# A change to a kernel

A Trainium2 kernel in Tile for eight cores. Each change is traced through the code before it is run; then its result is given, and at the end why.

## The inputs

From the reference program:

~~~python
D_MODEL = 1024
BATCH = 1
SEQ = 256
DEPTH = 1
RET_HEADS = 4
RET_QK_DIM = 64
RET_V_DIM = 128
RET_CHUNK = 128
RET_WIDTH = RET_HEADS * RET_V_DIM
MOBA_HEADS = 8
MOBA_HEAD_DIM = 64
MOBA_WIDTH = MOBA_HEADS * MOBA_HEAD_DIM
MOBA_BLOCK = 256
MOBA_TOPK = 3
MOBA_QBLOCK = 64
REL_BUCKETS = 32
REL_MAX_DIST = 128
D_FF = -(-8 * D_MODEL // (3 * 256)) * 256
MIX_WIDTH = RET_WIDTH + MOBA_WIDTH
IN_COLS = 2 * RET_HEADS * RET_QK_DIM + 2 * RET_WIDTH + 3 * MOBA_WIDTH
EPS = 1e-6
ROPE_BASE = 10000.0
kernel_name = "hybrid_retention_moba_sandwich_block"
_drawn_inputs = setup_float32
def setup_float32(seed: int = 0) -> dict:
    key = jax.random.key(0)
    ks = jax.random.split(key, 12)
    f32 = jnp.float32
    def w(k, shape, fan_in):
        return jax.random.normal(k, shape, f32) * fan_in ** -0.5
    def gain(k):
        return 1.0 + 0.02 * jax.random.normal(k, (DEPTH, D_MODEL), f32)
    return {
        "x": jax.random.normal(ks[0], (BATCH, SEQ, D_MODEL), f32),
        "w_in": w(ks[1], (DEPTH, D_MODEL, IN_COLS), D_MODEL),
        "w_out": w(ks[2], (DEPTH, MIX_WIDTH, D_MODEL), MIX_WIDTH),
        "pre_mix_norm": gain(ks[3]),
        "post_mix_norm": gain(ks[4]),
        "pre_ffn_norm": gain(ks[5]),
        "post_ffn_norm": gain(ks[6]),
        "rel_bias": 0.5 * jax.random.normal(ks[7], (REL_BUCKETS, MOBA_HEADS), f32),
        "w_gate": w(ks[8], (DEPTH, D_MODEL, D_FF), D_MODEL),
        "w_up": w(ks[9], (DEPTH, D_MODEL, D_FF), D_MODEL),
        "w_down": w(ks[10], (DEPTH, D_FF, D_MODEL), D_FF),
    }
def setup_float32(seed=0):
    import zlib
    import numpy as np
    out = dict(_drawn_inputs(seed))
    spreads = {}
    factors = {'post_mix_norm': 3.484, 'pre_ffn_norm': 3.235, 'post_ffn_norm': 4.753}
    for name, (base, spread) in spreads.items():
        noise = np.random.default_rng([zlib.crc32(name.encode()), seed]).standard_normal(out[name].shape)
        drawn = base * np.exp(spread * noise) if base else spread * noise
        out[name] = __import__('jax').numpy.asarray(drawn.astype(out[name].dtype))
    for name, factor in factors.items():
        out[name] = (out[name] * factor).astype(out[name].dtype)
    return out
def setup_inputs():
    return {k: jnp.asarray(v).astype(jnp.bfloat16) for k, v in setup_float32(0).items()}
~~~

## The kernel

This version passes the check below.

~~~python
import math
import numpy as np
import ml_dtypes
import concourse.bass as bass
from concourse import mybir
from concourse.libnrt import PhysicalAddress, get_dma_mask_from_physical, logical_to_physical_core_id
BF = mybir.dt.bfloat16
F32 = mybir.dt.float32
ACTF = mybir.ActivationFunctionType
ALU = mybir.AluOpType
AX = mybir.AxisListType
ENG = mybir.EngineType
EPS = 1e-6
def input_shard_spec():
    c8 = ("core_a", "core_b", "hbm")
    return {
        "w_gate": (None, None, c8),
        "w_up": (None, None, c8),
        "w_down": (None, c8, None),
    }
def _consts():
    bf = ml_dtypes.bfloat16
    p = np.arange(128)
    half = 32
    inv = 10000.0 ** (-np.arange(half, dtype=np.float64) / half)
    pos = np.arange(256, dtype=np.float64)
    ang = pos[None, :] * inv[:, None]
    c, s = np.cos(ang), np.sin(ang)
    cos = np.concatenate([c, c, c / 8, c / 8], 0)
    sin = np.concatenate([s, -s, s / 8, -s / 8], 0)
    lg = np.log1p(-np.exp(np.linspace(math.log(1 / 32), math.log(1 / 512), 4)))
    ret = np.zeros((4, 128, 512), np.float32)
    for h in range(4):
        dq = np.exp((pos - 128) * lg[h])
        d = np.concatenate([np.tile(dq, (64, 1)), np.tile(1.0 / dq, (64, 1))], 0)
        ret[h] = np.concatenate([cos * d, sin * d], 1)
    n = 255 - np.arange(384)
    nn = np.maximum(n, 0)
    nf = np.maximum(nn, 1).astype(np.float32)
    large = 16 + (np.log(nf / np.float32(16)) / np.float32(math.log(128 / 16)) * np.float32(16)).astype(np.int32)
    large = np.minimum(large, 31)
    buck = np.where(nn < 16, nn, large)
    hot = np.zeros((33, 384), np.float32)
    m = np.arange(384)
    hot[buck, m] = np.where(n >= 0, 1.0, 0.0)
    hot[32, m] = np.where(n >= 0, 0.0, -1e30)
    sel = np.zeros((4, 192), np.float32)
    sel[p // 32, p] = 1.0
    sel[p[0:64] % 4, 128 + p[0:64]] = 1.0
    return sel.astype(bf), ret.astype(bf), hot.astype(bf)
def kernel(tc, ins, outs):
    nc = tc.nc
    out = outs[0]
    names = ("sel", "ret", "hot")
    C = {k: nc.inline_tensor(a, "c_" + k) for k, a in zip(names, _consts())}
    x = ins["x"][0]
    w_in = ins["w_in"][0]
    w_out = ins["w_out"][0]
    with (
        tc.sbuf_pool(name="sb", bufs=1) as sb,
        tc.tile_pool(name="ps", bufs=1, space=bass.MemoryType.PSUM) as psp,
        tc.manual_schedule(engines={ENG.PE, ENG.Activation, ENG.DVE, ENG.SP}),
    ):
        def S(name, shape, dt=BF):
            return sb.tile(shape, dt, name=name, tag=name)
        def P(name, bank, shape, dt=F32):
            return psp.tile(shape, dt, name=name, tag=f"bank{bank}")
        x_sb = S("x_sb", [128, 2, 1024])
        win = S("win", [128, 8, 384])
        ident = S("ident", [128, 128])
        anti = S("anti", [128, 128])
        bsum = S("bsum", [128, 128], F32)
        esel = S("esel", [128, 4, 64])
        sel = S("sel", [4, 192])
        bs16 = S("bs16", [64, 64], F32)
        g2 = S("g2", [64, 256])
        g4 = S("g4", [4, 3, 256])
        rtab = S("rtab", [128, 512])
        swap = S("swap", [128, 128])
        mask = S("mask", [128, 128])
        hot = S("hot", [33, 384])
        rb = S("rb", [33, 8])
        g1r = S("g1r", [8, 128])
        wout = S("wout", [128, 8, 1024])
        wgu = S("wgu", [128, 8, 704])
        wd = S("wd", [128, 3, 1024])
        xs = S("xs", [128, 256])
        gn = S("gn", [128, 2, 256])
        eps = S("eps", [128, 1], F32)
        ones = S("ones", [128, 128])
        identf = S("identf", [128, 128], F32)
        junk = S("junk", [128, 512])
        def act(out, in_, f, **k):
            return nc.scalar.activation(out, in_, f, **k)
        def rsqrt(dst, src, n, tmp):
            act(tmp, src, ACTF.Ln, scale=1.0 / n, bias=eps[0:src.shape[0], :])
            act(dst, tmp, ACTF.Exp, scale=-0.5)
        mm = nc.tensor.matmul
        jp = P("jp", 7, [128, 512])
        def warm(n, cols=256):
            for _ in range(n):
                mm(jp[:, 0:cols], lhsT=junk[:, 0:128], rhs=junk[:, 0:cols], start=True, stop=True)
        nc.vector.memset(rb[:], 1.0)
        xv = x.rearrange("(t p) f -> p t f", p=128)
        wv = w_in.rearrange("(k p) c -> p k c", p=128)
        wo = w_out.rearrange("(r p) n -> p r n", p=128)
        nc.sync.dma_start(out=x_sb[:, 0, :], in_=xv[:, 0, :])
        nc.scalar.dma_start(out=g1r[:], in_=ins["pre_mix_norm"].rearrange("o (k p) -> (o k) p", p=128))
        nc.scalar.dma_start(out=x_sb[:, 1, :], in_=xv[:, 1, :])
        nc.gpsimd.dma_start(out=hot[:], in_=C["hot"][:, :])
        nc.scalar.dma_start(out=rb[0:32, :], in_=ins["rel_bias"][:, :])
        nc.scalar.preload_act_table_set("natural_log_exp_and_others")
        for dst, base, mult, step, cmpop in ((ident, 0, 1, -1, ALU.is_equal), (identf, 0, 1, -1, ALU.is_equal),
                                             (anti, -127, 1, 1, ALU.is_equal), (mask, 0, -1, 1, ALU.is_ge)):
            nc.gpsimd.memset(dst[:], 1.0)
            nc.gpsimd.affine_select(out=dst[:], in_=dst[:], compare_op=cmpop, fill=0.0, base=base,
                                    pattern=[[step, 128]], channel_multiplier=mult)
            if dst is identf:
                nc.gpsimd.dma_start(out=sel[:], in_=C["sel"][:, :])
                for i, nm in enumerate(("post_mix_norm", "pre_ffn_norm", "post_ffn_norm")):
                    nc.gpsimd.dma_start(out=g4[:, i, :], in_=ins[nm].rearrange("o (q f) -> (o q) f", q=4))
        def hit(view, base, pattern):
            nc.gpsimd.affine_select(out=view, in_=view, compare_op=ALU.not_equal, fill=fillv, base=base,
                                    pattern=pattern, channel_multiplier=1)
        nc.gpsimd.memset(bsum[:], 0.0)
        fillv = 1.0 / 1024
        for i in range(4):
            hit(bsum[:].rearrange("p (b c) -> p b c", b=4), -32 * i, [[0, 4], [-1, 32]])
        nc.gpsimd.memset(bs16[:], 1.0 / 1024)
        for base, mult, step in ((0, 1, -4), (3, -1, 4)):
            b4 = bs16[:].rearrange("p (a q) -> p a q", q=4)
            nc.gpsimd.affine_select(out=b4, in_=b4, compare_op=ALU.is_ge, fill=0.0, base=base,
                                    pattern=[[step, 16], [0, 4]], channel_multiplier=mult)
        nc.gpsimd.memset(esel[:], 0.0)
        fillv = 1.0
        for q in range(4):
            eq = esel[:, q, :].rearrange("p (a z) -> p z a", z=4)[:, q, :]
            for i in range(8):
                hit(eq, -16 * i, [[-1, 16]])
        nc.vector.memset(junk[:], 0.0)
        nc.vector.memset(eps[:], EPS)
        nc.vector.memset(ones[:], 1.0)
        warm(6)
        sw4 = swap[:].rearrange("p (b s c) -> p b s c", b=2, s=2)
        id4 = ident[:].rearrange("p (b s c) -> p b s c", b=2, s=2)
        for i in range(2):
            nc.vector.tensor_copy(sw4[:, :, i, :], id4[:, :, 1 - i, :])
        pid = nc.partition_id()
        j4 = pid % 4
        mixT = S("mixT", [128, 8, 32])
        mf = mixT[:].rearrange("p s f -> p (s f)")
        def own(arm):
            pick = S(f"pick{arm}", [128, 32])
            nc.vector.tensor_copy(pick[:], ident[:, bass.ds(j4 * 32, 32)])
            xsp = P(f"xsp{arm}", 2, [128, 256])
            def go():
                for q in range(4):
                    mm(xsp[32 * q:32 * q + 32, :], lhsT=pick[:], rhs=x_sb[:, arm, 256 * q:256 * q + 256],
                       start=True, stop=True)
                return lambda: nc.vector.tensor_copy(xs[:], xsp[:])
            return go
        def front(arm, mid=None, bve=None):
            def N(s):
                return f"{s}_{arm}"
            ss = S(N("ss"), [128, 2], F32)
            sq = S(N("sq"), [128, 1024])
            lr = S(N("lr"), [128, 2], F32)
            r1 = S(N("r1"), [128, 2], F32)
            warm(5)
            hT = S(N("hT"), [128, 8, 256])
            xt = [P(N(f"xt{i}"), (4, 5, 3, 6)[i], [128, 2, 256], BF) for i in range(4)]
            g1 = S(N("g1"), [128, 8], F32)
            def xT(t, ks):
                for k in ks:
                    nc.tensor.transpose(xt[k // 2][:, k % 2, t * 128:t * 128 + 128],
                                        x_sb[:, t, k * 128:k * 128 + 128], ident[:])
            xT(0, range(8))
            g1p = P(N("g1p"), 2, [128, 8], BF)
            nc.tensor.transpose(g1p[:], g1r[:], ident[0:8, 0:8])
            nc.vector.tensor_copy(g1[:], g1p[:])
            xT(1, range(4))
            if arm == 1:
                mid()
            xT(1, range(4, 8))
            for t in range(2):
                act(sq[:], x_sb[:, t, :], ACTF.Square, accum_out=ss[:, t:t + 1])
            if arm == 1:
                bve()
            for k in (0, 1, 2, 3, 4, 5, 7, 6):
                if k < 6 + arm:
                    nc.vector.tensor_scalar(hT[:, k, :], xt[k // 2][:, k % 2, :], g1[:, k:k + 1], None, ALU.mult)
                else:
                    act(hT[:, k, :], xt[k // 2][:, k % 2, :], ACTF.Copy, scale=g1[:, k:k + 1])
            rsqrt(r1[:], ss[:], 1024, lr[:])
            A = P(N("A"), 0, [128, 256])
            B = P(N("B"), 1, [128, 256])
            V = [P(N(f"V{t}"), 2 * (1 - t), [128, 128]) for t in range(2)] if arm == 0 else P(N("V"), 2, [128, 2, 128])
            rbp = P(N("rbp"), 3, [128, 256])
            rbc = S(N("rbc"), [128, 256], F32)
            oA, oB, oV = (0, 256, 128) if arm == 0 else (0, 128, 256)
            def pA(T, o, kk):
                for k in range(kk, kk + 4):
                    mm(T[:], lhsT=win[:, k, o:o + 128], rhs=hT[:, k, :], start=k == 0, stop=k == 7)
            def pV(kk):
                for k in range(kk, kk + 4):
                    for t in range(2):
                        mm(V[t][:] if arm == 0 else V[:, t, :], lhsT=hT[:, k, t * 128:t * 128 + 128],
                           rhs=win[:, k, oV:oV + 128], start=k == 0 and t * arm == 0, stop=k == 7 and (t == 1 or arm == 0))
            def pR():
                for t in range(2):
                    rt = r1[:, t:t + 1]
                    mm(rbp[:, t * 128:t * 128 + 128],
                       lhsT=bass.AP(tensor=rt.tensor, offset=rt.offset, ap=[rt.ap[0], [0, 128]]),
                       rhs=identf[:], start=True, stop=True)
                act(rbc[:], rbp[:], ACTF.Copy)
            v = S(N("v"), [128, 2, 128])
            def vevac():
                act(v[:, 0, :], V[0][:], ACTF.Copy, scale=r1[:, 0:1])
                nc.vector.tensor_scalar(v[:, 1, :], V[1][:], r1[:, 1:2], None, ALU.mult)
            pA(A, oA, 0)
            if arm == 0:
                pA(A, oA, 4)
                pR()
            else:
                pA(B, oB, 0)
                pA(A, oA, 4)
                pR()
                pA(B, oB, 4)
            return (A, B, V, rbc, v, vevac, r1, lambda: pA(B, oB, 0), lambda: pA(B, oB, 4),
                    lambda: pV(0), lambda: pV(4))
        with tc.If(pid < 4) as cmp:
            for o, c in ((0, 0), (64, 256)):
                nc.sync.dma_start(out=win[:, :, o:o + 64], in_=wv[:, :, bass.ds(j4 * 64 + c, 64)])
            nc.sync.dma_start(out=rtab[:], in_=C["ret"][bass.ds(j4, 1), :, :].rearrange("o p f -> (o p) f"))
            for o, c in ((256, 1024), (128, 512)):
                for kk in (0, 4):
                    nc.sync.dma_start(out=win[:, kk:kk + 4, o:o + 128],
                                      in_=wv[:, kk:kk + 4, bass.ds(j4 * 128 + c, 128)])
            A, B, V, rbc, v, vevac, r1, B0, B4, V0, V4 = front(0)
            ab = S("ab", [128, 2, 256])
            for i in range(2):
                nc.vector.tensor_tensor(ab[:, i, :], A[:], rtab[:, i * 256:i * 256 + 256], ALU.mult)
            B0()
            qk = [P(f"qk{i}", 4 + i, [64, 256]) for i in range(2)]
            for i in range(2):
                mm(qk[i][:], lhsT=ident[:, i * 64:i * 64 + 64], rhs=ab[:, 0, :], start=True, stop=False)
            for i in range(2):
                mm(qk[i][:], lhsT=swap[:, i * 64:i * 64 + 64], rhs=ab[:, 1, :], start=False, stop=True)
            B4()
            V0()
            qs = S("qs", [64, 256])
            ks = S("ks", [64, 256])
            nc.vector.tensor_tensor(qs[:], qk[0][:], rbc[0:64, :], ALU.mult)
            act(ks[:], qk[1][:], ACTF.Copy)
            gr = S("gr", [128, 256], F32)
            nc.vector.tensor_tensor(gr[:], B[:], rbc[:], ALU.mult)
            eg = S("eg", [128, 256], F32)
            grc = S("grc", [128, 256], F32)
            nc.vector.tensor_scalar(grc[:], gr[:], -40.0, None, ALU.max)
            std = P("std", 6, [128, 2, 128])
            sto = P("sto", 3, [128, 128])
            mm(std[:, 0, :], lhsT=ks[:, 0:128], rhs=qs[:, 0:128], start=True, stop=False)
            mm(std[:, 1, :], lhsT=ks[:, 128:256], rhs=qs[:, 128:256], start=False, stop=True)
            mm(sto[:], lhsT=ks[:, 0:128], rhs=qs[:, 128:256], start=True, stop=True)
            V4()
            sd = S("sd", [128, 2, 128])
            so = S("so", [128, 128])
            for t in range(2):
                nc.vector.scalar_tensor_tensor(sd[:, t, :], std[:, t, :], r1[:, t:t + 1], mask[:], ALU.mult, ALU.mult)
            act(so[:], sto[:], ACTF.Copy, scale=r1[:, 0:1])
            act(eg[:], grc[:], ACTF.Exp, scale=-1.0)
            vevac()
            act(eg[:], eg[:], ACTF.Ln, bias=1.0)
            orp = [P(f"orp{t}", 4 + t, [128, 128]) for t in range(2)]
            mm(orp[0][:], lhsT=v[:, 0, :], rhs=sd[:, 0, :], start=True, stop=True)
            mm(orp[1][:], lhsT=v[:, 0, :], rhs=so[:], start=True, stop=False)
            mm(orp[1][:], lhsT=v[:, 1, :], rhs=sd[:, 1, :], start=False, stop=True)
            osq = S("osq", [128, 2, 128])
            ssp = [P(f"ssp{t}", 1 + 2 * t, [128, 128]) for t in range(2)]
            og = S("og", [128, 256], F32)
            lro = S("lro", [128, 256], F32)
            rro = S("rro", [128, 256], F32)
            cols = [slice(128 * t, 128 * t + 128) for t in range(2)]
            gox = own(0)
            for t in range(2):
                act(osq[:, t, :], orp[t][:], ACTF.Square)
                mm(ssp[t][:], lhsT=ones[:], rhs=osq[:, t, :], start=True, stop=True)
                nc.vector.tensor_tensor(og[:, cols[t]], gr[:, cols[t]], orp[t][:], ALU.mult)
            gox = gox()
            warm(7)
            act(eg[:], eg[:], ACTF.Exp, scale=-1.0)
            for t in range(2):
                act(lro[:, cols[t]], ssp[t][:], ACTF.Ln, scale=1.0 / 128, bias=eps[:])
            nc.vector.tensor_tensor(og[:], og[:], eg[:], ALU.mult)
            for t in range(2):
                act(rro[:, cols[t]], lro[:, cols[t]], ACTF.Exp, scale=-0.5)
                nc.vector.tensor_tensor(mf[:, cols[t]], og[:, cols[t]], rro[:, cols[t]], ALU.mult)
            gox()
        with cmp.Else():
            for kk in (0, 4):
                for g in range(2):
                    nc.sync.dma_start(out=win[:, kk:kk + 4, 128 * g:128 * g + 128],
                                      in_=wv[:, kk:kk + 4, bass.ds(j4 * 128 + 1536 + 512 * g, 128)])
            def vload(kk):
                nc.sync.dma_start(out=win[:, kk:kk + 4, 256:384],
                                  in_=wv[:, kk:kk + 4, bass.ds(j4 * 128 + 2560, 128)])
            vload(0)
            vload(4)
            bias = S("bias", [128, 2, 256])
            bv = S("bv", [2, 384])
            bvp = P("bvp", 2, [2, 384])
            def mid():
                mm(bvp[:], lhsT=rb[:, bass.ds(j4 * 2, 2)], rhs=hot[:], start=True, stop=True)
            def bve():
                act(bv[:], bvp[:], ACTF.Copy)
                for h in range(2):
                    b = bv[h:h + 1, 0:256]
                    nc.sync.dma_start(out=bias[:, h, :], in_=bass.AP(
                        tensor=b.tensor, offset=b.offset, ap=[b.ap[0], [1, 128], [1, 256]]))
            A, B, V, rbc, v, vevac, r1, B0, B4, V0, V4 = front(1, mid, bve)
            V0()
            mq = S("mq", [128, 256])
            mk = S("mk", [128, 256])
            nc.vector.scalar_tensor_tensor(mq[:], A[:], 0.125, rbc[:], ALU.mult, ALU.mult)
            nc.vector.tensor_tensor(mk[:], B[:], rbc[:], ALU.mult)
            seg = [(h, t) for h in range(2) for t in range(2)]
            sc = [P(f"sc{i}", 3 + i, [128, 128 + 128 * t]) for i, (h, t) in enumerate(seg)]
            for i, (h, t) in enumerate(seg):
                mm(sc[i][:], lhsT=mq[64 * h:64 * h + 64, t * 128:t * 128 + 128],
                   rhs=mk[64 * h:64 * h + 64, 0:128 + 128 * t], start=True, stop=False)
            for i, (h, t) in enumerate(seg):
                mm(sc[i][:], lhsT=anti[:], rhs=bias[:, h, 128 - 128 * t:256], start=False, stop=True)
            V4()
            nmx = S("nmx", [128, 4], F32)
            sm = S("sm", [128, 4], F32)
            rs = S("rs", [128, 4], F32)
            pr = [S(f"pr{i}", [128, 128 + 128 * t]) for i, (h, t) in enumerate(seg)]
            pt = [S(f"pt{i}", [128, 128 + 128 * t]) for i, (h, t) in enumerate(seg)]
            ptp = [P(f"ptp{i}", (0, 1, 3, 4)[i], [128, 128 + 128 * t], BF) for i, (h, t) in enumerate(seg)]
            rsp = P("rsp", 5, [128, 256])
            rsb = S("rsb", [128, 256], F32)
            om = P("om", 6, [128, 256])
            for i in range(4):
                nc.vector.tensor_reduce(nmx[:, i:i + 1], sc[i][:], AX.X, ALU.max, negate=True)
                act(pr[i][:], sc[i][:], ACTF.Exp, bias=nmx[:, i:i + 1], accum_out=sm[:, i:i + 1])
            def trans(i):
                for o in range(0, 128 + 128 * (i % 2), 128):
                    nc.tensor.transpose(ptp[i][:, o:o + 128], pr[i][:, o:o + 128], ident[:])
            def omul(h):
                rows = slice(64 * h, 64 * h + 64)
                a, b = pt[2 * h], pt[2 * h + 1]
                mm(om[rows, 0:128], lhsT=v[:, 0, rows], rhs=a[:], start=True, stop=False)
                mm(om[rows, 128:256], lhsT=v[:, 0, rows], rhs=b[:, 0:128], start=False, stop=False)
                mm(om[rows, 128:256], lhsT=v[:, 1, rows], rhs=b[:, 128:256], start=False, stop=True)
            def ptc(i):
                nc.vector.tensor_copy(pt[i][:], ptp[i][:])
            for i in range(4):
                trans(i)
            ptc(0)
            for t in range(2):
                nc.vector.tensor_scalar(v[:, t, :], V[:, t, :], r1[:, t:t + 1], None, ALU.mult)
            ptc(1)
            ptc(2)
            nc.vector.reciprocal(rs[:], sm[:])
            ptc(3)
            omul(0)
            gox = own(1)
            for t in range(2):
                for h in range(2):
                    rt = rs[:, 2 * h + t:2 * h + t + 1]
                    mm(rsp[64 * h:64 * h + 64, t * 128:t * 128 + 128],
                       lhsT=bass.AP(tensor=rt.tensor, offset=rt.offset, ap=[rt.ap[0], [0, 64]]),
                       rhs=identf[:], start=True, stop=True)
            act(rsb[:], rsp[:], ACTF.Copy)
            omul(1)
            gox = gox()
            nc.vector.tensor_tensor(mf, om[:], rsb[:], ALU.mult)
            gox()
        def wo_load(a, b):
            nc.sync.dma_start(out=wout[:, a:b, :], in_=wo[:, a:b, :])
        wo_load(0, 2)
        wo_load(2, 4)
        wo_load(4, 6)
        wo_load(6, 8)
        wgv = ins["w_gate"][0].rearrange("(k two p) c -> two p k c", p=128, two=2)
        wuv = ins["w_up"][0].rearrange("(k two p) c -> two p k c", p=128, two=2)
        nc.vector.memset(wgu[0:1, :, 0:1], 0.0)
        nc.vector.memset(wgu[0:1, :, 384:385], 0.0)
        for h in range(2):
            nc.sync.dma_start(out=wgu[:, h::2, 0:352], in_=wgv[h])
            nc.sync.dma_start(out=wgu[:, h::2, 384:704], in_=wuv[h, :, :, 0:320])
        e1 = S("e1", [128, 8, 32])
        h2s = [S(f"h2s{h}", [128, 128]) for h in range(2)]
        E2 = ((0, 0, 1), (0, 1, 2), (0, 2, 4), (1, 0, 4))
        e2 = [S(f"e2_{i}", [128, 8, 32 * (b - a)]) for i, (h, a, b) in enumerate(E2)]
        E3 = ((0, 0, 96), (0, 96, 192), (0, 192, 256), (1, 0, 64), (1, 64, 128), (1, 128, 192), (1, 192, 256))
        fs = [S(f"fs{i}", [128, 4, b - a]) for i, (t, a, b) in enumerate(E3)]
        e3 = [S(f"e3_{i}", [128, 4, b - a]) for i, (t, a, b) in enumerate(E3)]
        fin = [S(f"fin{t}", [64, 256]) for t in range(2)]
        E4 = ((0, 0), (0, 1), (1, 0), (1, 1))
        e4 = [S(f"e4_{i}", [32, 8, 256]) for i in range(4)]
        for e in e4:
            nc.gpsimd.memset(e[:], 0.0)
        st = S("st", [128, 3, 4], F32)
        er = S("er", [128, 8, 32], F32)
        ng = 1 + len(E2) + len(E3) + len(E4) + 1
        with tc.collective(replica_groups=[list(range(8))],
                           shared_outs=[e1[:], er[:], *[e[:] for e in e2], *[e[:] for e in e3], *[e[:] for e in e4]], sems=ng) as cc:
            inc = cc.remote_dma_broadcast_einops(e1[:], mixT[:], remote_sem=cc.sems[0],
                                                 rearrange="R p S f -> S p R f")
            cc.wait_inc(cc.sems[0], inc, acquire=[e1[:]])
            gnp = P("gnp", 5, [128, 2, 256])
            g2p = P("g2p", 6, [64, 256])
            mm(gnp[:].rearrange("p a f -> p (a f)"), lhsT=sel[:, 0:128],
               rhs=g4[:, 0:2, :].rearrange("p a f -> p (a f)"), start=True, stop=True)
            mm(g2p[:], lhsT=sel[:, 128:192], rhs=g4[:, 2, :], start=True, stop=True)
            act(gn[:], gnp[:], ACTF.Copy)
            xsq = S("xsq", [128, 256])
            xsg = S("xsg", [128, 256])
            nc.vector.memset(st[:], 0.0)
            nc.vector.memset(st[:, 2, 0:1], 256 * EPS)
            act(xsq[:], xs[:], ACTF.Square, accum_out=st[:, 2, 3:4])
            act(g2[:], g2p[:], ACTF.Copy)
            nc.vector.tensor_tensor(xsg[:], xs[:], gn[:, 1, :], ALU.mult)
            nc.vector.tensor_scalar(st[:, 2, 3:4], st[:, 2, 3:4], 1.0 + 2.0 ** -14, 256 * EPS, ALU.mult, ALU.add)
            warm(4)
            mx = [P(f"mx{h}", 4 - h, [128, 128]) for h in range(2)]
            mg = [S(f"mg{h}", [128, 128], F32) for h in range(2)]
            j0 = [S(f"j0{h}", [128, 128]) for h in range(2)]
            j1 = [S(f"j1{h}", [128, 128]) for h in range(2)]
            j2 = [S(f"j2{h}", [128, 128]) for h in range(2)]
            for h in range(2):
                for r in range(8):
                    for q in range(4):
                        o = 256 * q + 128 * h
                        mm(mx[h][32 * q:32 * q + 32, :], lhsT=e1[:, r, :],
                           rhs=wout[:, r, o:o + 128], start=r == 0, stop=r == 7)
            sb4 = P("sb4", 5, [128, 4])
            def stat(h, j, i, dst, scale):
                nc.vector.tensor_tensor_reduce(out=dst[h][:], in0=mg[h][:], in1=i, scale=scale, scalar=0.0,
                                               op0=ALU.mult, op1=ALU.add, accum_out=st[:, h, j:j + 1])
            mgg = S("mgg", [128, 256])
            hc = [slice(128 * h, 128 * h + 128) for h in range(2)]
            sbd = P("sbd", 2, [128, 1])
            def gain(h):
                nc.vector.tensor_tensor(mg[h][:], mx[h][:], gn[:, 0, hc[h]], ALU.mult)
            gain(0)
            for h in range(2):
                act(j0[h][:], mx[h][:], ACTF.Square, accum_out=st[:, h, 0:1])
            for h in (2, 0, 1):
                mm(sbd[:], lhsT=bsum[:], rhs=st[:, h, 0:1], start=h == 2, stop=h == 1)
            stat(0, 1, xs[:, 0:128], j2, 2.0)
            act(j1[0][:], mg[0][:], ACTF.Square, accum_out=st[:, 0, 2:3])
            gain(1)
            for h in range(2):
                nc.vector.tensor_tensor(mgg[:, hc[h]], mg[h][:], gn[:, 1, hc[h]], ALU.mult)
            stat(1, 1, xs[:, 128:256], j2, 2.0)
            stat(1, 2, mg[1][:], j1, 1.0)
            ld = S("ld", [128, 1], F32)
            d = S("d", [128, 1], F32)
            rm = S("rm", [128, 1], F32)
            t1 = S("t1", [128, 1], F32)
            en = S("en", [128, 1], F32)
            lf = S("lf", [128, 1], F32)
            rf = S("rf", [128, 1], F32)
            rfs = S("rfs", [128, 32], F32)
            x1 = S("x1", [128, 257], F32)
            dd = S("dd", [128, 128])
            xT = [P(f"xT{h}", (6, 3)[h], [128, 128]) for h in range(2)]
            rfp = P("rfp", 5, [128, 32])
            u1 = S("u1", [128, 4], F32)
            act(ld[:], sbd[:], ACTF.Ln)
            act(d[:], ld[:], ACTF.Exp, scale=0.5)
            act(rm[:], ld[:], ACTF.Exp, scale=-0.5)
            nc.vector.tensor_scalar(dd[:], ident[:], d[:], None, ALU.mult)
            def sums(h):
                mm(sb4[:], lhsT=bsum[:], rhs=st[:, h, :], start=h == 2, stop=h == 1)
            sums(2)
            sums(0)
            for h in range(2):
                mm(xT[h][:], lhsT=mgg[:, hc[h]], rhs=ident[:], start=True, stop=False)
            warm(3)
            for h in range(2):
                mm(xT[h][:], lhsT=xsg[:, hc[h]], rhs=dd[:], start=False, stop=True)
            nc.vector.tensor_copy(h2s[0][:], xT[0][:])
            act(h2s[1][:], xT[1][:], ACTF.Copy)
            sums(1)
            nc.vector.tensor_copy(u1[:], sb4[:])
            nc.vector.scalar_tensor_tensor(t1[:], u1[:, 0:1], u1[:, 3:4], u1[:, 2:3], ALU.mult, ALU.add)
            nc.vector.scalar_tensor_tensor(en[:], u1[:, 1:2], d[:], t1[:], ALU.mult, ALU.add)
            act(lf[:], en[:], ACTF.Ln)
            act(rf[:], lf[:], ACTF.Exp, scale=-0.5)
            def rfpass():
                rt = rf[:, :]
                mm(rfp[:], lhsT=bass.AP(tensor=rt.tensor, offset=rt.offset, ap=[rt.ap[0], [0, 128]]),
                   rhs=identf[:, 0:32], start=True, stop=True)
            nc.vector.memset(wgu[0:1, 0, 352:353], 0.0)
            nc.sync.dma_start(out=wgu[:, :, 352:384],
                              in_=ins["w_up"][0].rearrange("(k p) c -> p k c", p=128)[:, :, 320:352])
            warm(5)
            for h in range(2):
                c = slice(128 * h, 128 * h + 128)
                nc.vector.scalar_tensor_tensor(x1[:, c], mg[h][:], rm[:], xs[:, c], ALU.mult, ALU.add)
            for i, (h, a, b) in enumerate(E2):
                inc = cc.remote_dma_broadcast_einops(e2[i][:], h2s[h][:, 32 * a:32 * b], remote_sem=cc.sems[1 + i],
                                                     repeat="R p f -> S p R f")
                cc.wait_inc(cc.sems[1 + i], inc, acquire=[e2[i][:]])
            warm(2)
            ffs = ((0, 128), (128, 128), (256, 96))
            gu = [[P(f"gu{i}{f}", f * 2 + i, [128, 256]) for f in range(2)] for i in range(2)]
            gx = P("gx", 4, [128, 384])
            def ffn(p, q, f, ii=(0, 1)):
                h, a, b = E2[p]
                k = 2 * q + h
                rhs = e2[p][:, :, 32 * (q - a):32 * (q - a) + 32]
                for i in ii:
                    if f < 2:
                        mm(gu[i][f][:], lhsT=wgu[:, k, 384 * i + 128 * f:384 * i + 128 * f + 128], rhs=rhs, start=k == 0, stop=k == 7)
                    elif f == 2:
                        mm(gx[64 * i:64 * i + 64, 0:256], lhsT=wgu[:, k, 384 * i + 256:384 * i + 320], rhs=rhs, start=k == 0, stop=False)
                    else:
                        mm(gx[64 * i:64 * i + 64, 256:384], lhsT=wgu[:, k, 320:384],
                           rhs=rhs[:, 4 * i:4 * i + 4, :], start=False, stop=k == 7)
            for p in range(3):
                for q in range(*E2[p][1:]):
                    ffn(p, q, 0)
                if p == 1:
                    rfpass()
                    nc.vector.tensor_copy(rfs[:], rfp[:])
                    nc.vector.tensor_scalar(x1[:, 256:257], en[:], EPS, None, ALU.mult)
                    nc.vector.memset(wd[0:1, :, 0:1], 0.0)
                    inc = cc.remote_dma_broadcast_einops(er[:], rfs[:], remote_sem=cc.sems[ng - 1], repeat="R p f -> S p R f")
                    cc.wait_inc(cc.sems[ng - 1], inc, acquire=[er[:]])
            x1h = S("x1h", [64, 2, 257], F32)
            nc.sync.dma_start(out=wd[:, 0:2, :],
                              in_=ins["w_down"][0, 0:256, :].rearrange("(k p) c -> p k c", p=128))
            nc.sync.dma_start(out=wd[0:96, 2, :], in_=ins["w_down"][0, 256:352, :])
            for t in range(2):
                for q in range(4):
                    o = 32 * q + 16 * t
                    nc.sync.dma_start(out=x1h[:].rearrange("(a q) t f -> q a t f", q=4)[q, :, t, :], in_=x1[o:o + 16, :])
            for f in (2, 3):
                for p in range(4):
                    for q in range(*E2[p][1:]):
                        ffn(p, q, f)
            for q in range(4):
                ffn(3, q, 0)
            aT = [S(f"aT{f}", [128, 2, 8, 16]) for f in range(3)]
            def glu(dst, g, u, n):
                nc.vector.tensor_tensor(dst.rearrange("p t s a -> p s t a"),
                                        g.rearrange("p (s t a) -> p s t a", s=n, t=2),
                                        u.rearrange("p (s t a) -> p s t a", s=n, t=2), ALU.mult)
            rx = S("rx", [96, 384], F32)
            erf = er[:].rearrange("p r a -> p (r a)")
            nc.vector.tensor_copy(rx[:, 0:256], erf[0:96, :])
            nc.vector.tensor_copy(rx[0:64, 256:384], erf[0:64, 0:128])
            nc.vector.tensor_copy(rx[64:96, 256:384], erf[64:96, 128:256])
            gs = [S(f"gs{f}", [128, 256], F32) for f in range(2)] + [S("gs2", [96, 384], F32)]
            sg = [S(f"sg{f}", [128, 256], F32) for f in range(2)] + [S("sg2", [96, 384], F32)]
            def gate(f):
                g, r = (gu[0][f][:], erf) if f < 2 else (gx[0:96, :], rx[:])
                nc.vector.tensor_tensor(gs[f][:], g, r, ALU.mult)
                act(sg[f][:], gs[f][:], ACTF.Silu)
            for i in range(2):
                for p in range(4):
                    for q in range(*E2[p][1:]):
                        ffn(p, q, 1, (i,))
            gate(2)
            gate(0)
            glu(aT[2][0:64], sg[2][0:64, 0:256], gx[64:128, 0:256], 8)
            for u in range(2):
                glu(aT[2][64:96, :, 4 * u:4 * u + 4, :], sg[2][64 * u:64 * u + 32, 256:384],
                    gx[32 + 64 * u:64 + 64 * u, 256:384], 4)
            glu(aT[0][:], sg[0][:], gu[1][0][:], 8)
            gate(1)
            glu(aT[1][:], sg[1][:], gu[1][1][:], 8)
            nc.scalar.preload_act_table_set("natural_log_exp_and_others")
            fp = [P(f"fp{i}", (6, 5, 4, 0, 1, 2, 3)[i], [128, 4, b - a]) for i, (t, a, b) in enumerate(E3)]
            def dn(i, f):
                t, a, b = E3[i]
                m = ffs[f][1]
                mm(fp[i][:], lhsT=aT[f][0:m, t].rearrange("p s a -> p (s a)"),
                   rhs=wd[0:m, f, :].rearrange("p (q s) -> p q s", q=4)[:, :, a:b], start=f == 0, stop=f == 1)
            def e3send(i):
                sm3 = cc.sems[1 + len(E2) + i]
                inc = cc.remote_dma_broadcast_einops(e3[i][:], fs[i][:], remote_sem=sm3,
                                                     rearrange="R (S a) q f -> S (R a) q f", sizes={"a": 16})
                cc.wait_inc(sm3, inc, acquire=[e3[i][:]])
            for i, f in ((0, 0), (1, 0), (2, 0), (0, 2), (1, 2), (2, 2), (0, 1), (1, 1), (2, 1)):
                dn(i, f)
            for i in range(7):
                if i > 2:
                    for f in (0, 2, 1):
                        dn(i, f)
                if i in (1, 4, 6):
                    act(fs[i][:], fp[i][:], ACTF.Copy)
                else:
                    nc.vector.tensor_copy(fs[i][:], fp[i][:])
                e3send(i)
            FO = ((0, 0, 256, (0, 1, 2)), (1, 0, 128, (3, 4)), (1, 128, 256, (5, 6)))
            fo = [P(f"fo{k}", (7, 6, 5)[k], [64, b - a]) for k, (t, a, b, ii) in enumerate(FO)]
            fg = S("fg", [64, 2, 256], F32)
            so4 = S("so4", [64, 8], F32)
            lo = S("lo", [64, 2], F32)
            ro = S("ro", [64, 2], F32)
            fb = [P(f"fb{t}", 4 * (1 - t), [64, 1]) for t in range(2)]
            def fsum(k):
                t, a, b, ii = FO[k]
                for i in ii:
                    c, d = E3[i][1:]
                    for q in range(4):
                        mm(fo[k][:, c - a:d - a], lhsT=esel[:, q, :], rhs=e3[i][:, q, :],
                           start=q == 0 and i == ii[0], stop=q == 3 and i == ii[-1])
                j3 = S(f"j3{k}", [64, b - a])
                act(j3[:], fo[k][:], ACTF.Square, accum_out=so4[:, k:k + 1])
                nc.vector.tensor_tensor(fg[:, t, a:b], fo[k][:], g2[:, a:b], ALU.mult)
            def fbs(t, kk):
                for k in kk:
                    mm(fb[t][:], lhsT=bs16[:], rhs=so4[:, k:k + 1], start=k == kk[0], stop=k == kk[-1])
            def root(t, exp):
                if exp:
                    act(ro[:, t:t + 1], lo[:, t:t + 1], ACTF.Exp, scale=-0.5)
                else:
                    act(lo[:, t:t + 1], fb[t][:], ACTF.Ln, bias=x1h[:, t, 256:257])
            def final(t):
                nc.vector.scalar_tensor_tensor(fin[t][:], fg[:, t, :], ro[:, t:t + 1], x1h[:, t, 0:256], ALU.mult, ALU.add)
            fsum(0)
            fsum(1)
            fbs(0, (0,))
            root(0, False)
            root(0, True)
            final(0)
            fsum(2)
            fbs(1, (1, 2))
            root(1, False)
            root(1, True)
            final(1)
            for arm in tc.SwitchCoreId([ENG.Pool]):
                rank = arm.logical % 8
                phys = [logical_to_physical_core_id(arm.logical - rank + r, arm.node_id_4, trn_type="TRN2")
                        for r in range(8)]
                pa = PhysicalAddress.from_phys(phys[0], node_id=arm.node_id_4)
                for i, (t, v) in enumerate(E4):
                    cc.remote_dma(e4[i][:, rank, :], fin[t][32 * v:32 * v + 32, :], remote_sem=cc.sems[ng - 5 + i],
                                  pid=pa.pnc, routing_id=pa.rid,
                                  dma_engine_mask=get_dma_mask_from_physical(phys[rank], phys[0]))
                if rank == 0:
                    inc = sum(bin(get_dma_mask_from_physical(p, phys[0])).count("1") for p in phys)
                    for i in range(4):
                        cc.wait_inc(cc.sems[ng - 5 + i], inc, acquire=[e4[i][:]])
        for i, (t, v) in enumerate(E4):
            (nc.scalar if (t, v) == (0, 1) else nc.sync).dma_start(out=out[0].rearrange("(r t v a) (q f) -> t v (a q) r f", r=8, t=2, v=2, q=4)[t, v],
                              in_=e4[i][:])
~~~

## The check

Each version is built for the chip and then run in the instruction-level simulator with its race detector on. The run must end, and the outputs must be finite and agree with the reference within bounds. A version can fail by a data race, a semaphore race, a deadlock, NaN or inf, wrong values, a read of memory that it has not written, or a refusal by the build. The simulator fills memory that was never written with NaN and refuses most reads of bytes that still belong to an earlier tile. Tile gives a tile its slot at its first write; tiles of one tag take their slots in the order in which the code first writes them, while other ready work may be reordered; a deadlock over slots is found when the kernel is built.

## Change 1, to the kernel above

~~~diff
--- before.py
+++ after.py
@@ -399,8 +399,6 @@
         fin = [S(f"fin{t}", [64, 256]) for t in range(2)]
         E4 = ((0, 0), (0, 1), (1, 0), (1, 1))
         e4 = [S(f"e4_{i}", [32, 8, 256]) for i in range(4)]
-        for e in e4:
-            nc.gpsimd.memset(e[:], 0.0)
         st = S("st", [128, 3, 4], F32)
         er = S("er", [128, 8, 32], F32)
         ng = 1 + len(E2) + len(E3) + len(E4) + 1
~~~

### Trace

1. The diff has one hunk. It deletes `for e in e4:` and `nc.gpsimd.memset(e[:], 0.0)`. The buffers touched are the four SBUF tiles `e4_0` to `e4_3`, each `[32, 8, 256]` bf16, 4096 bytes per partition. No PSUM bank, semaphore number, tag or shape changes; `ng` stays 1 + 4 + 7 + 4 + 1 = 17.

2. Remaining accesses to `e4`. The collective names them in `shared_outs=[... *[e[:] for e in e4]]`. The Pool switch writes them with `cc.remote_dma(e4[i][:, rank, :], fin[t][32 * v:32 * v + 32, :], ...)`. The rank 0 arm acquires them with `cc.wait_inc(cc.sems[ng - 5 + i], inc, acquire=[e4[i][:]])`. The last loop reads them with `dma_start(out=..., in_=e4[i][:])`. The deleted memset was the only local write.

3. Does the tile still get a place and a declared writer? The other shared outputs `e1`, `er`, `e2` and `e3` have no memset before the collective either; the first accesses of `e3` are the same three kinds: shared out, remote write, acquire. So the declaration and the acquire carry the slot for that form. Each `e4_{i}` has its own tag in a pool with `bufs=1`, so no slot rotation starts and no earlier tile of the tag exists. Nothing printed makes the build refuse this, and no slot cycle appears.

4. Semaphores: the memset was a local Pool instruction and incremented none of `cc.sems`. The four `e4` semaphores are `cc.sems[12]` to `cc.sems[15]`; `er` uses `cc.sems[16]`, and `e3` uses 5 to 11. Rank 0 still waits for the sum of the mask bit counts over eight senders. The counts are unchanged, so no wait loses its increment and the deletion introduces no hang.

5. Does core 0 still receive every byte of `e4`? For i = 0, (t, v) = (0, 0), rank 0 sends `fin[0][0:32, :]` into `e4[0][:, 0, :]`; rank 3 sends into `[:, 3, :]`; rank 7 into `[:, 7, :]`. For i = 3, (1, 1), the source is `fin[1][32:64, :]`. Eight slabs of 256 columns fill all 8 × 256 columns on 32 partitions. Destination rows cover 0 to 31. On core 0 each tile is completely written, and `acquire=[e4[i][:]]` orders the output DMA behind those writes. Core 0 loses nothing through the deletion; a write-after-write between its old memset and the remote data also disappears.

6. What do cores 1 to 7 receive? The destination is fixed by `pa = PhysicalAddress.from_phys(phys[0], ...)`, with `pid=pa.pnc, routing_id=pa.rid`. Rank 3 therefore writes core 0's `e4`, never its own. No instruction in any arm targets `phys[1]` to `phys[7]`. On those seven cores, the 32 × 8 × 256 elements of each `e4` tile now have no writer at all.

7. Do those cores read the tiles? The condition `if rank == 0:` covers only the waits. The final loop `for i, (t, v) in enumerate(E4):` stands outside the switch and outside the collective, with no core test. Core 3 thus issues all four DMAs: i = 0, 2 and 3 on `nc.sync`, and i = 1, (0, 1), on `nc.scalar`. Each source is the whole `e4[i][:]`. Previously it read zeros; now it reads bytes that nothing on that core or any other core has written.

8. Could `shared_outs` or a local remote send count as filling the bytes? Declaring an address writes no data, and the send names another core's memory. Could the bytes be leftovers from another tile? Their tags are unique, so the memory is fresh and holds the simulator's NaN fill.

9. Could the reads be harmless because only core 0's result matters? The passing version put zeros in the other cores' outputs, so those copies were evidently not each compared alone with the reference. How outputs of eight cores are combined is not printed. The read itself still happens on seven cores.

10. Weighing: the certain fault on every schedule is the output DMA's source on ranks 1 to 7, which is never-written SBUF. NaN in those `out` copies would be the alternative label. Build, races and semaphores show nothing new. The forecast is a read of unwritten memory, met at the final loop; a pass remains only if those cores' output DMAs go unexamined.

Verdict before the run: it reads memory that it has not written, or goes out of bounds (chance of passing: 10 in 100).

### Result

The version read memory that it had not written, or went out of bounds.

~~~text
concourse.bass_interp.WorkerFailure: Worker process crashed during simulation: 2 (exit code 1), 3 (exit code 1), 4 (exit code 1), 5 (exit code 1), 6 (exit code 1), 7 (exit code 1)
Worker 2 raised RuntimeError: Attempt to read data for sbuf tensor e4_0_655 (id: 101) accessed memory that's uninitialized
(The other workers' errors are in this exception's `raised`, and on stderr.)
~~~

## Why change 1 failed

Another version passed the same check. Against the failing version:

~~~diff
--- before.py
+++ after.py
@@ -140,6 +140,9 @@
         nc.vector.memset(junk[:], 0.0)
         nc.vector.memset(eps[:], EPS)
         nc.vector.memset(ones[:], 1.0)
+        e4 = [S(f"e4_{t}", [64, 8, 256]) for t in range(2)]
+        for t in range(2):
+            nc.vector.memset(e4[t][:], 0.0)
         warm(6)
         sw4 = swap[:].rearrange("p (b s c) -> p b s c", b=2, s=2)
         id4 = ident[:].rearrange("p (b s c) -> p b s c", b=2, s=2)
@@ -397,11 +400,9 @@
         fs = [S(f"fs{i}", [128, 4, b - a]) for i, (t, a, b) in enumerate(E3)]
         e3 = [S(f"e3_{i}", [128, 4, b - a]) for i, (t, a, b) in enumerate(E3)]
         fin = [S(f"fin{t}", [64, 256]) for t in range(2)]
-        E4 = ((0, 0), (0, 1), (1, 0), (1, 1))
-        e4 = [S(f"e4_{i}", [32, 8, 256]) for i in range(4)]
         st = S("st", [128, 3, 4], F32)
         er = S("er", [128, 8, 32], F32)
-        ng = 1 + len(E2) + len(E3) + len(E4) + 1
+        ng = 1 + len(E2) + len(E3) + 2 + 1
         with tc.collective(replica_groups=[list(range(8))],
                            shared_outs=[e1[:], er[:], *[e[:] for e in e2], *[e[:] for e in e3], *[e[:] for e in e4]], sems=ng) as cc:
             inc = cc.remote_dma_broadcast_einops(e1[:], mixT[:], remote_sem=cc.sems[0],
@@ -638,14 +639,16 @@
                 phys = [logical_to_physical_core_id(arm.logical - rank + r, arm.node_id_4, trn_type="TRN2")
                         for r in range(8)]
                 pa = PhysicalAddress.from_phys(phys[0], node_id=arm.node_id_4)
-                for i, (t, v) in enumerate(E4):
-                    cc.remote_dma(e4[i][:, rank, :], fin[t][32 * v:32 * v + 32, :], remote_sem=cc.sems[ng - 5 + i],
+                for t in range(2):
+                    cc.remote_dma(e4[t][:, rank, :], fin[t][:], remote_sem=cc.sems[ng - 3 + t],
                                   pid=pa.pnc, routing_id=pa.rid,
                                   dma_engine_mask=get_dma_mask_from_physical(phys[rank], phys[0]))
                 if rank == 0:
                     inc = sum(bin(get_dma_mask_from_physical(p, phys[0])).count("1") for p in phys)
-                    for i in range(4):
-                        cc.wait_inc(cc.sems[ng - 5 + i], inc, acquire=[e4[i][:]])
-        for i, (t, v) in enumerate(E4):
-            (nc.scalar if (t, v) == (0, 1) else nc.sync).dma_start(out=out[0].rearrange("(r t v a) (q f) -> t v (a q) r f", r=8, t=2, v=2, q=4)[t, v],
-                              in_=e4[i][:])
+                    for t in range(2):
+                        cc.wait_inc(cc.sems[ng - 3 + t], inc, acquire=[e4[t][:]])
+        for t in range(2):
+            for v in range(2):
+                (nc.sync, nc.scalar)[v].dma_start(
+                    out=out[0].rearrange("(r t v a) (q f) -> t v (a q) r f", r=8, t=2, v=2, q=4)[t, v],
+                    in_=e4[t][32 * v:32 * v + 32])
~~~

The final loop, `for i, (t, v) in enumerate(E4):`, stands outside the switch and outside `if rank == 0:`, so all eight cores issue `dma_start(... in_=e4[i][:])`. The only writers of `e4` after the deletion are the `cc.remote_dma` sends, and every sender addresses `phys[0]` through `pid=pa.pnc, routing_id=pa.rid`. Core 0 receives eight slabs, `[:, rank, :]` for ranks 0 to 7, and its reads wait through `acquire=[e4[i][:]]`. Workers 2 to 7, cores 1 to 6 (and by the code core 7, which the message does not list) have no writer, and the count announced in the rank 0 arm does not protect them: reads after the join wait for the largest count over the arms, but the join pads the other arms up to it, so on these cores the wait passes with no data landed. Worker 2 fails at `e4_0`, the first tile read.

The deciding rule, that a read of unwritten SBUF is refused, comes from the check's text and the message. In the passing kernel `nc.gpsimd.memset(e[:], 0.0)` wrote all four tiles on every core.

The repair's `nc.vector.memset(e4[t][:], 0.0)`, hunk 1, restores a full write of both new tiles. It cures the read by giving the seven cores defined zeros; their `out` is still not the result. On a chip those cores would store leftover SBUF bytes to their own `out`; whether that matters depends on how the eight outputs are combined, which is not printed.

The trace in hindsight. The forecast was right. Steps 6 and 7 decided it: all sends go to `phys[0]`, while the final loop has no core test. The likeness in step 3 holds only for the slot and the build. Step 3 says of `e3` that "the first accesses of `e3` are the same three kinds: shared out, remote write, acquire"; true, but "`e1`, `er`, `e2` and `e3` have no memset" does not make the cases alike for the data: those broadcasts reach all eight cores, whereas `e4` is sent to one. The trace itself draws that difference in step 6, so the verdict is untouched. The result settles step 8's doubt: declaring a shared output does not count as filling the bytes. Step 9's doubt about combining outputs stays open.

To carry over. When a change deletes the initial fill of a buffer that remote sends complete on one core only, check whether the other cores still read that buffer in code outside the rank test.
